# A change to a kernel

A Trainium2 kernel in raw Bass. Each change is traced through the code before it is run; then its result is given, and at the end why.

## The inputs

From the reference program:

~~~python
D_MODEL = 1024
BATCH = 1
SEQ = 512
DEPTH = 2
CHUNK = 64
Q_BLOCK = 128
EPS = 1e-6
NEG_INF = -1e30
MLA_HEADS = 8
QK_NOPE = 64
QK_ROPE = 32
V_HEAD = 64
Q_LORA = 256
KV_LORA = 128
ROPE_THETA = 10000.0
MLA_WIDTH = MLA_HEADS * V_HEAD
POOL_WINDOWS = (2, 4, 8, 16)
POOL_GROUPS = 4
POOL_GROUP_DIM = 64
POOL_WIDTH = POOL_GROUPS * POOL_GROUP_DIM
POOL_MAX_WIN = 16
SGU_BLOCK = 128
SGU_GROUPS = 4
SGU_GROUP_DIM = 64
SGU_WIDTH = SGU_GROUPS * SGU_GROUP_DIM
CONV_K = 3
CONV_WIDTH = 256
N_BRANCH = 4
D_FF = ((8 * D_MODEL + 3 * 256 - 1) // (3 * 256)) * 256
IN_SIZES = (Q_LORA, KV_LORA, QK_ROPE, POOL_WIDTH, SGU_WIDTH, SGU_WIDTH,
            CONV_WIDTH, CONV_WIDTH, CONV_WIDTH, N_BRANCH * D_MODEL)
IN_WIDTH = sum(IN_SIZES)
DEPTH_2 = 1
GRID_W = 64
CTX_LEN = 256
NA_HEADS = 8
NA_HEAD_DIM = 64
NA_WIN_ROWS = 8
NA_WIN_COLS = 16
GLA_HEADS = 4
GLA_DK = 64
GLA_DV = 128
GLA_GATE_RANK = 16
GLA_GATE_TAU = 16.0
GLA_LOG_ALPHA_MIN = -1.0
GLA_CHUNK = 64
N_MOD = 6
def setup_inputs(seed=0):
    out = dict(first_inputs(seed))
    for name, value in second_inputs(seed + 1).items():
        if name != "x":
            out[name + "_2"] = value
    return out
def setup_inputs(seed=0):
    import zlib
    import numpy as np
    out = dict(_drawn_inputs(seed))
    spreads = {}
    factors = {'g_cq': 7.263,
     'g_ckv': 4.575,
     'ctx_2': 5.787,
     'c_ctx_2': 3.493,
     'b_mod_2': 6.276,
     'norm1_g_2': 8.0,
     'norm2_g_2': 8.0,
     'na_q_norm_g_2': 8.0,
     'na_k_norm_g_2': 8.0,
     'na_rpb_2': 8.0,
     'gla_w_alpha_2': 6.223,
     'gla_b_alpha_2': 4.224,
     'gla_norm_g_2': 8.0,
     'w_branch_na_2': 2.981}
    for name, (base, spread) in spreads.items():
        noise = np.random.default_rng([zlib.crc32(name.encode()), seed]).standard_normal(out[name].shape)
        drawn = base * np.exp(spread * noise) if base else spread * noise
        out[name] = __import__('jax').numpy.asarray(drawn.astype(out[name].dtype))
    for name, factor in factors.items():
        out[name] = (out[name] * factor).astype(out[name].dtype)
    return out
~~~

## The kernel

This version passes the check below. Parts that the changes do not touch are left out, as marked.

~~~python
import numpy as np
import concourse.bass as bass
from concourse import mybir
from contextlib import ExitStack
F32 = mybir.dt.float32
F32R = mybir.dt.float32r
ALU = mybir.AluOpType
ACT = mybir.ActivationFunctionType
AXX = mybir.AxisListType.X
P, S, D, KT, TT = 128, 512, 1024, 8, 4
DEPTH, HEADS, FT, CTX = 2, 8, 22, 256
EPS = 1e-6
SCALE_MLA = (64 + 32) ** -0.5
# ... lines 14 to 20 stand in the diff
    FIRST_USE[_name] = tuple(_t)
    _t = [a + b for a, b in zip(_t, _n)]
BANK_USES = tuple(_t)
# ... lines 24 to 63 left out
C_IDENT, C_ONES, C_ROPE, C_INV, C_WIN, C_EPS, C_MASKQ, C_MASKK, N_CONST = 0, 128, 256, 768, 800, 802, 803, 931, 1059
class Count:
    def __init__(self, sem):
        self.sem, self.base, self.n, self.outer = sem, 0, 0, []
    def inc(self, ins):
        ins.then_inc(self.sem, 1)
# ... lines 70 to 75 left out
    def leave(self, rounds):
        base, n, per = self.outer.pop()
        assert self.n == per, (self.sem, self.n, per)
        self.base, self.n = base, n + per * rounds
def build(nc, io):
    NB = io["weights"].shape[0]
    ctx = ExitStack()
    with ctx:
        top = [((nc.sbuf_base + 63) // 64) * 64]
        def at(name, shape, offset, dt=F32):
            return nc.alloc_sbuf_tensor_at(name, shape, dt, offset=offset)
# ... lines 87 to 100 left out
        const = keep("const", [P, N_CONST])
# ... lines 102 to 105 left out
        mx, negmax, rowsum, rinv = (keep(n, [P, 4]) for n in ("mx", "negmax", "rowsum", "rinv"))
# ... lines 107 to 115 left out
        q_scale_st = keep("q_scale_st", [P, 2, TT])
        root_o, rroot_o = keep("root_o", [P, 16]), keep("rroot_o", [P, 16])
        totals, decay = keep("totals", [P, 4, 8]), keep("decay", [P, 4, 8])
        phase = top[0]
        def region(start):
            pos = [start]
            def put(name, shape, dt=F32):
                t = at(name, shape, pos[0], dt)
                pos[0] += (nbytes(shape) + 63) // 64 * 64
                assert pos[0] <= nc.sbuf_usable_end, (name, pos[0])
                return t
            return put, pos
        mix, mix_end = region(phase)
# ... lines 129 to 135 stand in the diff
        s2, s4 = early("s2", [P, 2, 16 + S]), early("s4", [P, 2, 16 + S])
        pooled = early("pooled", [P, 2, S])
        cq_raw = early("cq_raw", [P, 3, S])
        s_u, s_v = early("s_u", [P, 2, S]), early("s_v", [P, TT, 256])
        cv_c, cv_b = early("cv_c", [P, 2, S]), early("cv_b", [P, 2, S])
        cv_z = early("cv_z", [P, 2, 2 + S])
        rope_scr = early("rope_scr", [64, 2, S])
        late, late_pos = region(mix_end[0])
# ... lines 144 to 154 stand in the diff
        y = at("y", [P, KT, S], act_hi_at)
        mod_acc = at("mod_acc", [P, 32, P], act_lo_at)
        high, _ = region(rows_pos[0] + 2 * FT * S * 4)
        mod_raw = high("mod_raw", [P, 4, 1024])
        root_row_c, rstd_row_c = rows("root_row_c", [P, CTX]), rows("rstd_row_c", [P, CTX])
# ... lines 160 to 184 left out
        bias = lay("bias", [P, 2, 16, 64], 48)
        na_q, na_k = lay("na_q", [P, S], 56), lay("na_k", [P, 768], 58)
        na_prob, na_prob_t = lay("na_prob", [P, 2, 768], 86), lay("na_prob_t", [P, 2, 6, P], 92)
# ... lines 188 to 195 stand in the diff
            return second[:, start:start + n]
        def mod(group, k, n=1):
            return mod_sb[:, group[0], group[1] + k:group[1] + k + n]
        swap = const[:, C_ROPE:C_ROPE + P]
        ident, ones = const[:, C_IDENT:C_IDENT + P], const[:, C_ONES:C_ONES + P]
        rope = const[:, C_ROPE:C_ROPE + S]
        inv16 = const[:, C_INV:C_INV + 32].rearrange("p (c t) -> p c t", c=2)
        eps = const[:, C_EPS:C_EPS + 1]
# ... lines 204 to 208 left out
        bank = [ctx.enter_context(nc.psum_tensor(f"bank{i}", [P, 512], F32)) for i in range(8)]
        def sem(name):
            return ctx.enter_context(nc.semaphore(name))
        const_loaded, params_loaded = sem("const_loaded"), sem("params_loaded")
        x_loaded = [sem(f"x_loaded{k}") for k in range(KT)]
        raw_loaded = [sem("raw_loaded0"), sem("raw_loaded1")]
        hi_split, blocks_split, blocks_done = sem("hi_split"), sem("blocks_split"), sem("blocks_done")
        bank_free = [sem(f"bank_free{b}") for b in range(8)]
        x_ready = sem("x_ready")
        y_sq, y_sum, root_done, spread_done, bc_done = (sem(n) for n in (
            "y_sq", "y_sum", "root_done", "spread_done", "bc_done"))
        x_sq, x_summed, x_root = sem("x_sq"), sem("x_summed"), sem("x_root")
        t_ready, hi_ready, lo_ready = sem("t_ready"), sem("hi_ready"), sem("lo_ready")
        cq_ss, cq_root, cq_spread, cq_bc, cqn_t, cqn_hi, cqn_lo = (sem(n) for n in (
            "cq_ss", "cq_root", "cq_spread", "cq_bc", "cqn_t", "cqn_hi", "cqn_lo"))
        pooled_ready, sv_root, vn_ready, conv_ready, small_done, sgu_ready, br_hi_ready, br_lo_ready, q_rope_ready, \
            k_rope_ready = (sem(n) for n in (
                "pooled_ready", "sv_root", "vn_ready", "conv_ready", "small_done", "sgu_ready", "br_hi_ready",
# ... lines 227 to 232 stand in the diff
        q_rope_done = sem("q_rope_done")
        k_nope_done, dve_step, stored = sem("k_nope_done"), sem("dve_step"), sem("stored")
        cs_loaded, cs_ready, mod_used, mods_done, mod_ready = (sem(n) for n in (
            "cs_loaded", "cs_ready", "mod_used", "mods_done", "mod_ready"))
        mod_loaded = [sem(f"mod_loaded{j}") for j in range(4)]
        g_pre_loaded, ident_placed = sem("g_pre_loaded"), sem("ident_placed")
        ctx_loaded, second_loaded, part_done = sem("ctx_loaded"), sem("second_loaded"), sem("part_done")
        swap_loaded = sem("swap_loaded")
        ctx_squared, ctx_ss, ctx_root, ctx_t, ctx_hi, ctx_lo = (sem(n) for n in ("ctx_squared", "ctx_ss", "ctx_root", "ctx_t", "ctx_hi", "ctx_lo"))
        neg_ready, exp_ready, ln_ready, totals_ready, decay_ready, exps_ready, exp_step, exps_done, kend_ready, \
            qk_ready = (sem(n) for n in (
                "neg_ready", "exp_ready", "ln_ready", "totals_ready", "decay_ready", "exps_ready", "exp_step",
                "exps_done", "kend_ready", "qk_ready"))
        k_rope_2, q_rope_2, k_root, k_spread, q_root, o_root, o_spread, att_ready, y_t, y_hi_ready, y_lo_ready = (
            sem(n) for n in ("k_rope_2", "q_rope_2", "k_root", "k_spread", "q_root", "o_root", "o_spread", "att_ready",
                             "y_t", "y_hi_ready", "y_lo_ready"))
        bias_loaded = [sem("bias_loaded0"), sem("bias_loaded1")]
        na_staged, na_scored, na_negmax, na_prob_ready, na_turned, na_prob_t_ready, na_pv, bias_used = (
            sem(n) for n in ("na_staged", "na_scored", "na_negmax", "na_prob_ready", "na_turned", "na_prob_t_ready",
                             "na_pv", "bias_used"))
        k_squares = sem("k_squares")
# ... lines 254 to 262 left out
        def use(stage, b, k, l):
            return BANK_USES[b] * l + FIRST_USE[stage][b] + k
# ... lines 265 to 294 left out
        def _(pool):
            def split(b, j):
# ... lines 297 to 299 left out
                nc.gpsimd.tensor_tensor(w_lo[:, j, :], w_raw[:, j, :], w_hi[:, j, :].bitcast(F32),
                                        ALU.subtract).then_inc(blocks_split, 1)
# ... lines 302 to 317 left out
        def _(pe):
# ... lines 319 to 330 left out
            def free(b, n):
                pe.wait_ge(bank_free[b], n + 1)
            def y_norm_sums(n):
                nc.tensor.transpose(bank[7][:, P:2 * P], ident, ident).then_inc(ident_placed, 1)
# ... lines 335 to 397 left out
            def ffn(b0, lo0, ordinal, down_ordinal, f0, odd=0, norm=None):
# ... lines 399 to 408 left out
                with pe.Fori(0, 2) as i:
                    for m in range(4):
                        free(m, down_ordinal(m) + i)
                        for part in range(3):
                            pe.wait_ge(f_lo_ready, f0 + 2 + (16 if part < 2 else FT))
                            block_product(b0 + 2 * FT + 12 * i + 3 * m + part, bank[m][:, :], (3 * m + part + odd) % 2,
# ... lines 415 to 426 stand in the diff
                        for j in range(2):
# ... lines 428 to 435 stand in the diff
                                last = product(bank[2 + j][:, :], (3 * pr + odd) % 2, 4 * j + k, at_hi[:, k, :],
                                               at_lo[:, k, :], k == 0, k == 3)
                        last.then_inc(blocks_done, 1)
            def w_out(l, b_out, which, at, odd=0):
                _, _, _, _, m_hi, m_lo, _ = at
                for m in range(KT):
                    free(m % 4, which("out", m % 4, m // 4, l))
# ... lines 443 to 452 left out
            with pe.Fori(0, DEPTH) as l:
# ... lines 454 to 466 left out
                for u, b in ((4, B_PIN[0]), (5, B_PIN[1]), (6, B_SU), (7, B_SU + 1)):
# ... lines 468 to 470 left out
                    if u == 5:
                        for v in range(3):
                            pe.wait_ge(bank_free[v], use("early", v, 0, l) + 2)
# ... lines 474 to 544 left out
                with pe.Fori(0, HEADS // 2) as i:
                    for s in range(2):
                        h = 8 * l + 2 * i + s
                        b0 = BL * l + B_HEAD + 8 * i + 4 * s
                        def nth(b, k):
                            return use("head", b, (2 if b < 3 else 1) * (2 * i + s) + k, l)
# ... lines 551 to 565 stand in the diff
                                last = nc.tensor.transpose(bank[4 + kt][:, (qt - kt) * P:(qt - kt) * P + P],
                                                           prob[:, at_p:at_p + P], ident)
                            last.then_inc(prob_turned, 1)
                        pe.wait_ge(br_lo_ready, 6 * l + 6)
                        take(b0 + 3)
                        for j in range(3):
                            free(j, nth(j, 1))
                            for k in range(2):
# ... lines 574 to 587 stand in the diff
                y_norm_spread(2 * l)
                ffn(BL * l + B_FFN, 16 * l + 8, lambda b: use("ffn", b, 0, l), lambda b: use("down", b, 0, l), FT * l,
                    norm=2 * l + 1)
# ... lines 591 to 697 left out
            def keys_turned(p):
                for d in range(2):
                    c = 2 * d + p
                    keys = la if d == 0 else cum
# ... lines 702 to 866 left out
        def _(act):
            run = nc.scalar.activation
            def evacuated(u, l):
                act.wait_ge(bank_free[u % 4], use("early", u % 4, u // 4, l) + 2)
            def rows_out(n, b0, per):
                run(root[:, 4:5], ones[:, 0:1], ACT.Sqrt)
                for t in range(KT):
# ... lines 874 to 877 left out
                    if t == KT - 1:
                        act.wait_ge(y_sum, 8 * n + 8 + 2)
                        run(root[:, 0:4], bank[7][:, 0:4], ACT.Sqrt, bias=eps, scale=1.0 / D).then_inc(root_done, 1)
                    run(y[:, t, :], bank[m][:, :], ACT.Copy).then_inc(bank_free[m], 1)
# ... lines 882 to 886 left out
            def x_norm(n):
                act.wait_ge(x_summed, 8 * n + 8 + 2)
                run(root_row, bank[7][:, :], ACT.Sqrt, bias=eps, scale=1.0 / D).then_inc(x_root, 1)
            def apply_hi(l):
                for k in range(KT):
                    act.wait_ge(t_ready, 8 * l + k + 1)
                    run(act_hi[:, k, :], tmp[:, k % 4, :], ACT.Copy).then_inc(hi_ready, 1)
            def ffn(b0, ordinal, f0):
                with act.Fori(0, FT // 2) as i:
                    for j in range(2):
# ... lines 897 to 899 left out
                        run(f_hi[:, 2 * i + j, :], tmp[:, 2 + j, :], ACT.Copy).then_inc(f_hi_ready, 1)
            def ffn_scaled(b0, ordinal, f0):
                with act.Fori(0, FT // 2) as i:
                    for j in range(2):
                        act.wait_ge(bank_free[2 * j], ordinal(2 * j) + i + 2)
                        run(tmp[:, j, :], tmp[:, j, :], ACT.Silu).then_inc(silu_done, 1)
                        act.wait_ge(f_ready, f0 + 2 * i + j + 1)
# ... lines 907 to 915 stand in the diff
                        for j in range(2):
                            act.wait_ge(blocks_done, b0 + j + 1)
                            act.wait_ge(bank_free[2 + j], which("bra", 2 + j, 2 * i + pr, l) + 1)
                            run(gates[:, j, :], bank[j][:, :], ACT.Sigmoid).then_inc(bank_free[j], 1)
                        for j in range(2):
                            m = 4 * i + 2 * pr + j
                            act.wait_ge(mrg_ready, 8 * l + m + 1)
                            run(m_hi[:, m, :], tmp[:, 2 + j, :], ACT.Copy).then_inc(mrg_hi_ready, 1)
            act.dma_start(const[:, :], io["const"]).then_inc(const_loaded, 16)
# ... lines 925 to 931 left out
            with act.Fori(0, DEPTH) as l:
# ... lines 933 to 939 left out
                for u in (4, 5):
                    act.wait_ge(blocks_done, BL * l + B_PIN[u - 4] + 1)
                    run(pin[:, u - 4, 16:], bank[u % 4][:, :], ACT.Copy).then_inc(bank_free[u % 4], 1)
                act.wait_ge(cq_ss, l + 1)
                run(root_c[:, 0:4], bank[7][:, 0:4], ACT.Sqrt, bias=eps, scale=1.0 / 256)
                run(root_c[:, 4:8], bank[7][:, 4:8], ACT.Sqrt, bias=eps, scale=1.0 / 128).then_inc(cq_root, 1)
                for u in (6, 7):
                    act.wait_ge(blocks_done, BL * l + B_SU + u - 5)
                    run(s_u[:, u - 6, :], bank[u % 4][:, :], ACT.Copy).then_inc(bank_free[u % 4], 1)
                act.wait_ge(blocks_done, BL * l + B_SV + 2)
                for tt in range(TT):
                    run(cv_b[:, tt // 2, tt % 2 * 256:tt % 2 * 256 + 256], bank[tt][:, 0:256], ACT.Square, accum_out=ss_v[:, tt:tt + 1])
                    run(s_v[:, tt, :], bank[tt][:, 0:256], ACT.Copy).then_inc(bank_free[tt], 1)
                for u in range(8, 12):
                    evacuated(u, l)
                run(root_v[:, :], ss_v[:, :], ACT.Sqrt, bias=eps, scale=1.0 / 256).then_inc(sv_root, 1)
                for j in range(3):
                    act.wait_ge(cqn_t, 3 * l + j + 1)
                    run(br_hi[:, j, :], cq_raw[:, j, :], ACT.Copy).then_inc(cqn_hi, 1)
                for u in (12, 13):
                    act.wait_ge(blocks_done, BL * l + B_CVC + u - 11)
                    run(cv_c[:, u % 2, :], bank[u % 4][:, :], ACT.Copy).then_inc(bank_free[u % 4], 1)
                act.wait_ge(blocks_done, BL * l + B_UQN + 1)
                for m in range(4):
                    u = 16 + m
                    run(q_nope[:, m, :], bank[u % 4][:, :], ACT.Copy).then_inc(bank_free[u % 4], 1)
                for u in (20, 21):
                    act.wait_ge(blocks_done, BL * l + B_CVB + u - 19)
                    run(cv_b[:, u % 2, :], bank[u % 4][:, :], ACT.Copy).then_inc(bank_free[u % 4], 1)
                for m in range(4):
                    u = K_NOPE_USE[m]
                    act.wait_ge(k_nope_done, 4 * l + m + 1)
                    run(k_nope[:, m, :], bank[u % 4][:, :], ACT.Copy).then_inc(bank_free[u % 4], 1)
# ... lines 973 to 977 left out
                for j in range(2):
                    act.wait_ge(conv_ready, 2 * l + j + 1)
                    run(br_hi[:, 4 + j, :], tmp[:, j, :], ACT.Copy).then_inc(br_hi_ready, 1)
                for c in range(2):
# ... lines 982 to 986 left out
                    run(br_hi[:, c, :], tmp[:, 2 + c, :], ACT.Copy).then_inc(br_hi_ready, 1)
                for c in range(2):
                    act.wait_ge(sgu_ready, 4 * l + 2 * c + 2)
                    run(br_hi[:, 2 + c, :], s_u[:, c, :], ACT.Copy).then_inc(br_hi_ready, 1)
                with act.Fori(0, HEADS // 2) as i:
                    for s in range(2):
                        h = 8 * l + 2 * i + s
                        b0 = BL * l + B_HEAD + 8 * i + 4 * s
                        def sigmoid(j):
                            act.wait_ge(blocks_done, b0 + j + 1)
                            run(gate[:, j, :], bank[j][:, :], ACT.Sigmoid).then_inc(bank_free[j], 1)
# ... lines 998 to 1001 left out
                        for qt in range(TT):
                            keys, at_p = (qt + 1) * P, qt * (qt + 1) // 2 * P
                            act.wait_ge(negmax_ready, 4 * h + qt + 1)
                            run(prob[:, at_p:at_p + keys], bank[4 + qt][:, 0:keys], ACT.Exp,
                                bias=negmax[:, qt:qt + 1], scale=SCALE_MLA,
                                accum_out=rowsum[:, qt:qt + 1]).then_inc(prob_ready, 1)
                        sigmoid(1)
# ... lines 1009 to 1016 stand in the diff
                    act.wait_ge(x_ready, 16 * l + 8 + k + 1)
                    run(act_hi[:, k, :], resid[:, k, :], ACT.Copy, scale=col(G_PRE_FFN, k)).then_inc(hi_ready, 1)
# ... lines 1019 to 1021 left out
                ffn_scaled(BL * l + B_FFN, lambda b: use("ffn", b, 0, l), FT * l)
# ... lines 1023 to 1031 left out
            run(root_row_c[:, :], bank[6][:, 0:CTX], ACT.Sqrt, bias=eps, scale=1.0 / D).then_inc(ctx_root, 1)
# ... lines 1033 to 1078 left out
            for j, c in enumerate((0, 2, 1, 3)):
                start, end = (cum, la) if c < 2 else (la, cum)
                act.wait_ge(exps_ready, j + 1)
                run(k_inv[:, c, :], start[:, c, 0:S], ACT.Exp, scale=-1.0).then_inc(exp_step, 1)
# ... lines 1083 to 1124 left out
            for h in range(4):
                act.wait_ge(y_t, h + 1)
                run(y_hi[:, h, :], o_gla[:, h, :], ACT.Copy).then_inc(y_hi_ready, 1)
            with act.Fori(0, 2) as i:
                for pr in range(2):
                    b0 = B2_NA + 6 * i + 3 * pr
                    for s in range(2):
# ... lines 1132 to 1139 left out
                        def turned_out(qt):
# ... lines 1141 to 1144 left out
                            run(na_prob_t[:, qt % 2, 4:6, :].rearrange("p t k -> p (t k)"),
                                bank[5 + 2 * (qt % 2)][:, 0:CTX], ACT.Copy).then_inc(na_prob_t_ready, 1)
# ... lines 1147 to 1173 left out
        def _(dve):
# ... lines 1175 to 1177 left out
            def did(ins):
                step.inc(ins)
                dve.wait_ge(step.sem, step.value())
# ... lines 1181 to 1192 left out
            def y_norm(n):
# ... lines 1194 to 1196 left out
                v.tensor_tensor(spread[:, 0:4, :], bank[7][:, P:2 * P].unsqueeze(1).to_broadcast([P, 4, P]),
                                rroot[:, 0:4].unsqueeze(2).to_broadcast([P, 4, P]), ALU.mult).then_inc(spread_done, 1)
# ... lines 1199 to 1203 left out
            def x_norm(n):
                dve.wait_ge(step.sem, x_norm_later(n))
# ... lines 1206 to 1218 left out
            def add_rows(gains, x0, then=None):
# ... lines 1220 to 1226 left out
                for k in range(KT):
                    following = scaled(k + 1) if k < KT - 1 else None
                    dve.wait_ge(step.sem, there)
# ... lines 1230 to 1235 left out
            def ffn_scaled(rstd_there, b0, ordinal, f0):
                with dve.Fori(0, FT // 2) as i:
                    for j in range(2):
                        dve.wait_ge(blocks_done, b0 + 4 * i + 2 * j + 1)
                        dve.wait_ge(f_lo_ready, f0 + 2 * i + j + 1)
                        dve.wait_ge(step.sem, rstd_there)
# ... lines 1242 to 1250 left out
                        v.tensor_tensor(f_lo[:, 2 * i + j, :], tmp[:, 2 + j, :], f_hi[:, 2 * i + j, :].bitcast(F32),
                                        ALU.subtract).then_inc(f_lo_ready, 1)
            def ffn(b0, ordinal, f0):
                with dve.Fori(0, FT // 2) as i:
                    for j in range(2):
# ... lines 1256 to 1259 left out
                            .then_inc(bank_free[2 * j + 1], 1)
                        dve.wait_ge(f_hi_ready, f0 + 2 * i + j + 1)
                        v.tensor_tensor(f_lo[:, 2 * i + j, :], tmp[:, 2 + j, :], f_hi[:, 2 * i + j, :].bitcast(F32),
# ... lines 1263 to 1272 stand in the diff
                        for j in range(2):
                            m = 4 * i + 2 * pr + j
                            n = which("bra", 2 + j, 2 * i + pr, l)
                            dve.wait_ge(blocks_done, b0 + 3)
                            dve.wait_ge(bank_free[j], which("bra", j, 2 * i + pr, l) + 2)
# ... lines 1278 to 1283 left out
                        for j in range(2):
                            m = 4 * i + 2 * pr + j
                            dve.wait_ge(mrg_hi_ready, 8 * l + m + 1)
                            v.tensor_tensor(m_lo[:, m, :], tmp[:, 2 + j, :], m_hi[:, m, :].bitcast(F32),
                                            ALU.subtract).then_inc(mrg_lo_ready, 1)
            def modulation(l, t):
                for u in range(3 * t, 3 * t + 3):
# ... lines 1291 to 1293 left out
                    for k in (2 * j, 2 * j + 1):
                        raw = mod_raw[:, j, k % 2 * 512:k % 2 * 512 + 512]
                        for who in ((1, 0) if g == 0 else (0,)):
                            sums, to = bank[4 + who][:, :], (8 * g if who == 0 else 24) + 4 * half
                            if k > 0:
                                dve.wait_ge(step.sem, mod_there[who])
# ... lines 1300 to 1303 left out
                            else:
                                ins = v.scalar_tensor_tensor(sums, raw, cs[:, who, k:k + 1], bank[4 + who][:, :],
# ... lines 1306 to 1308 left out
                    dve.wait_ge(step.sem, mod_there[0])
# ... lines 1310 to 1314 left out
            v.memset(mx[:, :], 0.0).then_inc(acc_ready, 1)
# ... lines 1316 to 1323 left out
            for j in range(2):
                v.memset(negmax[:, j:j + 1], 0.0).then_inc(f_lo_ready, 1)
                v.memset(rinv[:, j:j + 1], 0.0).then_inc(mrg_lo_ready, 1)
# ... lines 1327 to 1332 left out
            with dve.Fori(0, DEPTH) as l:
                step.enter(l, PER_LAYER)
                dve.wait_ge(x_ready, 16 * l + 8)
                def evacuated(u):
                    dve.wait_ge(bank_free[u % 4], use("early", u % 4, u // 4, l) + 2)
# ... lines 1338 to 1340 left out
                did(v.memset(w_sgu[64:128, :, 0:64], 0.0))
                v.memset(pin[:, :, 0:16], 0.0)
                did(v.memset(cv_z[:, :, 0:2], 0.0))
                dve.wait_ge(blocks_done, BL * l + B_KR[1] + 1)
                v.tensor_tensor(rope_scr[0:32, 0, :], bank[3][0:32, :], rope[0:32, :], ALU.mult)
                v.tensor_tensor(rope_scr[0:32, 1, :], bank[3][64:96, :], rope[64:96, :], ALU.mult)\
                    .then_inc(bank_free[3], 1)
                evacuated(3)
# ... lines 1349 to 1354 stand in the diff
                for u in (4, 5):
                    evacuated(u)
                did(v.tensor_tensor(s2[:, :, 1:], pin[:, :, 1:], pin[:, :, :-1], ALU.add))
                did(v.tensor_tensor(s4[:, :, 3:], s2[:, :, 3:], s2[:, :, 1:-2], ALU.add))
                did(v.tensor_tensor(s2[:, 1, 7:], s4[:, 1, 7:], s4[:, 1, 3:-4], ALU.add))
                did(v.tensor_tensor(s4[:, 1, 15:], s2[:, 1, 15:], s2[:, 1, 7:-8], ALU.add))
# ... lines 1361 to 1432 left out
                with dve.Fori(0, HEADS // 2) as i:
# ... lines 1434 to 1437 left out
                    for s in range(2):
                        h = 8 * l + 2 * i + s
# ... lines 1440 to 1445 stand in the diff
                        for qt in range(TT):
                            dve.wait_ge(scored, 4 * h + qt + 1)
                            did(v.tensor_reduce(mx[:, qt:qt + 1], bank[4 + qt][:, 0:(qt + 1) * P], AXX, ALU.max))
# ... lines 1449 to 1459 stand in the diff
                            n = use("head", j, 2 * (2 * i + s) + 1, l)
                            dve.wait_ge(bank_free[j], n + 1)
                            if j == 0:
                                dve.wait_ge(acc_ready, h + 1)
                            dst = acc[:, m, :] if j == 0 else tmp[:, j, :]
                            v.tensor_tensor(dst, gate[:, j, :], bank[j][:, :], ALU.mult).then_inc(bank_free[j], 1)
                            dve.wait_ge(bank_free[j], n + 2)
                            if j == 1:
                                did(v.tensor_tensor(acc[:, m, :], acc[:, m, :], tmp[:, j, :], ALU.add))
# ... lines 1469 to 1479 stand in the diff
                y_squares(2 * l)
                for m in range(4):
                    dve.wait_ge(bank_free[m], use("out", m, 0, l) + 3)
                y_norm(2 * l)
                def rows_low(k):
                    dve.wait_ge(hi_ready, 8 * (2 * l + 1) + k + 1)
                    v.scalar_tensor_tensor(act_lo[:, k, :], resid[:, k, :], col(G_PRE_FFN, k),
                                           act_hi[:, k, :].bitcast(F32), ALU.mult, ALU.subtract).then_inc(lo_ready, 1)
# ... lines 1488 to 1492 left out
                for m in range(4):
                    dve.wait_ge(bank_free[m], use("down", m, 0, l) + 3)
# ... lines 1495 to 1510 left out
            def apply_mod(a, gain, shift):
                def low(k):
                    dve.wait_ge(hi_ready, 8 * a + k + 1)
                    v.scalar_tensor_tensor(act_lo[:, k, :], tmp[:, k % 4, :], mod(shift, k),
                                           act_hi[:, k, :].bitcast(F32), ALU.add, ALU.subtract).then_inc(lo_ready, 1)
# ... lines 1516 to 1529 left out
            for k in range(KT):
                dve.wait_ge(ctx_hi, k + 1)
                v.scalar_tensor_tensor(hc_lo[:, k, :], ctx_n[:, k, :], mod(M_SHIFT1C, k),
                                       hc_hi[:, k, :].bitcast(F32), ALU.add, ALU.subtract).then_inc(ctx_lo, 1)
# ... lines 1534 to 1579 left out
            for r in range(3):
                v.tensor_copy(spread[:, :, :].rearrange("p j (s c) -> p (j s) c", s=2),
                              rroot_k[:, 16 * r:16 * r + 16].unsqueeze(2).to_broadcast([P, 16, 64])).then_inc(k_spread, 1)
# ... lines 1583 to 1602 left out
            for p in range(2):
                if p == 1:
                    ready(dve, "o1")
                for d in range(2):
# ... lines 1607 to 1612 left out
                    for n in order:
# ... lines 1614 to 1617 left out
                        ins = v.scalar_tensor_tensor(
# ... lines 1619 to 1662 left out
            for h in range(4):
                dve.wait_ge(y_hi_ready, h + 1)
                ins = v.tensor_tensor(y_lo[:, h, :], o_gla[:, h, :], y_hi[:, h, :].bitcast(F32), ALU.subtract)
# ... lines 1666 to 1668 left out
            with dve.Fori(0, 2) as i:
                step.enter(i, NA_STEPS)
                for pr in range(2):
# ... lines 1672 to 1674 left out
                    v.tensor_copy(q_scale_st[:, :, :].rearrange("p s t -> p (s t)"), q_scale_pairs[:, 2 * i + pr, :])\
                        .then_inc(na_staged, 1)
                    dve.wait_ge(na_staged, 2 * i + pr + 1)
                    for s in range(2):
                        h = 4 * i + 2 * pr + s
                        dve.wait_ge(bias_loaded[s], 32 * i + 16 * pr + 16)
# ... lines 1681 to 1698 stand in the diff
                                for j, b in ((0, 2), (1, 0)):
                                    m = 4 * i + 2 * pr + j
                                    dve.wait_ge(blocks_done, b0 + 3)
# ... lines 1702 to 1843 left out
def constants():
# ... lines 1845 to 1851 left out
    t = np.arange(16)
    for g, w in enumerate((2, 4, 8, 16)):
        rows = slice(64 * (g % 2), 64 * (g % 2) + 64)
# ... lines 1855 to 1862 stand in the diff
    from concourse.bass_utils import run_bass_kernel_spmd
    a = {k: np.asarray(v) for k, v in inputs.items()}
    arrays = {
# ... lines 1866 to 1868 left out
        "const": constants(),
        "ctx": a["ctx_2"][0].T.reshape(KT, P, CTX).transpose(1, 0, 2),
# ... lines 1871 to 1885 left out
~~~

## The check

Each version is built for the chip and then run in the instruction-level simulator with its race detector on. The run must end, and the outputs must be finite and agree with the reference within bounds. A version can fail by a data race, a semaphore race, a deadlock, NaN or inf, wrong values, a read of memory that it has not written, or a refusal by the build. The simulator fills memory that was never written with NaN and refuses most reads of bytes that still belong to an earlier tile.

## Change 1, to the kernel above

~~~diff
--- before.py
+++ after.py
@@ -14,7 +14,7 @@
 BL = 140
 B_CQ, B_KR, B_PIN, B_SU, B_SV, B_CVC, B_CVX, B_CVB = 0, (3, 5), (4, 6), 7, 9, 11, 13, 16
 B_UQN, B_UQR, B_UKV, B_HEAD, B_BRA, B_OUT, B_FFN, B_DOWN = 15, 18, 19, 20, 52, 64, 72, 116
-USES = [("early", (10, 10, 10, 10)), ("head", (16, 16, 16, 8)), ("turn", (1, 1, 1, 1)), ("bra", (4, 4, 4, 4)),
+USES = [("early", (10, 10, 10, 10)), ("head", (16, 16, 16, 4)), ("bra", (4, 4, 4, 4)),
         ("out", (2, 2, 2, 2)), ("ffn", (11, 11, 11, 11)), ("down", (2, 2, 2, 2))]
 FIRST_USE, _t = {}, [0, 0, 0, 0]
 for _name, _n in USES:
@@ -129,7 +129,7 @@
         q_nope, k_nope = mix("q_nope", [P, 4, S]), mix("k_nope", [P, 4, S])
         v_tok = mix("v_tok", [P, TT, 8, 64])
         q_rope = mix("q_rope", [64, 4, S])
-        k_st = mix("k_st", [96, 2, S])
+        k_st = mix("k_st", [100, 2, S])
         br_hi, br_lo = mix("br_hi", [P, 6, S], F32R), mix("br_lo", [P, 6, S], F32R)
         early, _ = region(mix_end[0])
         pin = early("pin", [P, 2, 16 + S])
@@ -144,11 +144,12 @@
         acc = late("acc", [P, KT, S])
         gate = late("gate", [P, 3, S])
         mrg_at = late_pos[0]
-        q_st = late("q_st", [96, 2, S])
-        prob, prob_t = late("prob", [P, 1280]), late("prob_t", [P, 1280])
-        o_tok = late("o_tok", [P, TT, S])
+        prob, prob_t = late("prob", [P, 1280]), late("prob_t", [P, 2, 1280])
+        v_st = late("v_st", [P, TT, 2, 64])
+        q_st = at("q_st", [100, 2, S], (nc.sbuf_usable_end - 4096) // 64 * 64)
+        oa_hi, oa_lo = at("oa_hi", [P, 4, S], phase, F32R), at("oa_lo", [P, 4, S], phase + 8192, F32R)
         merge, _ = region(mrg_at)
-        mrg_hi, mrg_lo = at("mrg_hi", [P, KT, S], phase, F32R), merge("mrg_lo", [P, KT, S], F32R)
+        mrg_hi, mrg_lo = at("mrg_hi", [P, KT, S], phase + 16384, F32R), merge("mrg_lo", [P, KT, S], F32R)
         rows, rows_pos = region(phase)
         f_hi = at("f_hi", [P, FT, S], rows_pos[0], F32R)
         f_lo = at("f_lo", [P, FT, S], rows_pos[0] + FT * S * 4, F32R)
@@ -188,8 +189,9 @@
         gate_2 = lay("gate_2", [P, 3, S], 98)
         o_hi, o_lo = lay("o_hi", [P, 4, S], 0, F32R), lay("o_lo", [P, 4, S], 8, F32R)
         mrg_hi_2, mrg_lo_2 = lay("mrg_hi_2", [P, KT, S], 40, F32R), lay("mrg_lo_2", [P, KT, S], 56, F32R)
-        merge_1 = (br_hi, br_lo, gate, acc, mrg_hi, mrg_lo, o_tok)
+        merge_1 = (oa_hi, oa_lo, gate, acc, mrg_hi, mrg_lo, None)
         merge_2 = (o_hi, o_lo, gate_2, acc_2, mrg_hi_2, mrg_lo_2, o_tok_2)
+        v_pairs = v_tok[:, :, :, :].rearrange("p t (m s) d -> p t m (s d)", s=2)
         v_na_heads = v_na[:, :, :].rearrange("p t (h d) -> p t h d", h=8)
         q_scale_pairs = q_scale[:, :, :].rearrange("p (m s) t -> p m (s t)", s=2)
         def sec(start, n=1):
@@ -227,6 +229,7 @@
                 "br_lo_ready", "q_rope_ready", "k_rope_ready"))
         staged, scored, negmax_ready, prob_ready, prob_turned, prob_t_ready, pv_done, acc_ready = (sem(n) for n in (
             "staged", "scored", "negmax_ready", "prob_ready", "prob_turned", "prob_t_ready", "pv_done", "acc_ready"))
+        prob_normed, oa_hi_ready, masks_ready = sem("prob_normed"), sem("oa_hi_ready"), sem("masks_ready")
         turned, turn_hi, mrg_ready, mrg_hi_ready, mrg_lo_ready = (sem(n) for n in (
             "turned", "turn_hi", "mrg_ready", "mrg_hi_ready", "mrg_lo_ready"))
         silu_done, f_ready, f_hi_ready, f_lo_ready = (sem(n) for n in ("silu_done", "f_ready", "f_hi_ready", "f_lo_ready"))
@@ -415,12 +418,14 @@
                                           f_hi, f_lo, range(8 * part, min(8 * part + 8, FT)), part == 0, part == 2)
             def merging(l, b_bra, which, at, odd=0):
                 at_hi, at_lo, _, _, _, _, rows_in = at
-                pe.wait_ge(bank_free[3], which("turn", 3, 0, l) + 1)
-                for f in range(4):
-                    free(f, which("turn", f, 0, l))
-                    for tt in range(TT):
-                        last = nc.tensor.transpose(bank[f][:, tt * P:tt * P + P], rows_in[:, tt, f * P:f * P + P], ident)
-                    last.then_inc(turned, 1)
+                if rows_in is not None:
+                    pe.wait_ge(bank_free[3], which("turn", 3, 0, l) + 1)
+                    for f in range(4):
+                        free(f, which("turn", f, 0, l))
+                        for tt in range(TT):
+                            last = nc.tensor.transpose(bank[f][:, tt * P:tt * P + P], rows_in[:, tt, f * P:f * P + P],
+                                                       ident)
+                        last.then_inc(turned, 1)
                 with pe.Fori(0, 2) as i:
                     for pr in range(2):
                         b0 = b_bra + 6 * i + 3 * pr
@@ -428,8 +433,11 @@
                             free(j, which("bra", j, 2 * i + pr, l))
                             full(b_bra + 6 * i + 3 * pr + j, bank[j][:, :], (3 * pr + j + odd) % 2)
                         take(b0 + 2)
-                        for f in range(4):
-                            pe.wait_ge(bank_free[f], which("turn", f, 0, l) + 2)
+                        if rows_in is not None:
+                            for f in range(4):
+                                pe.wait_ge(bank_free[f], which("turn", f, 0, l) + 2)
+                        else:
+                            pe.wait_ge(bank_free[3], which("head", 3, 3, l) + 2)
                         for j in range(2):
                             free(2 + j, which("bra", 2 + j, 2 * i + pr, l))
                             for k in range(4):
@@ -551,15 +559,18 @@
                         free(0, nth(0, 0))
                         full(b0, bank[0][:, :], 0)
                         pe.wait_ge(staged, h + 1)
+                        if s == 0:
+                            pe.wait_ge(masks_ready, 2 * l + 2)
+                        else:
+                            pe.wait_ge(prob_t_ready, 4 * h)
                         for qt in range(TT):
-                            out, keys = bank[4 + qt], (qt + 1) * P
-                            mm(out[:, 0:keys], q_st[:, s, qt * P:keys], k_st[:, s, 0:keys], start=True, stop=False)
-                            mm(out[:, qt * P:keys], const[0:1, C_MASKQ:C_MASKQ + P], const[0:1, C_MASKK:C_MASKK + P],
-                               start=False, stop=True).then_inc(scored, 1)
+                            keys = (qt + 1) * P
+                            mm(bank[4 + qt][:, 0:keys], q_st[:, s, qt * P:keys], k_st[:, s, 0:keys],
+                               start=True, stop=True).then_inc(scored, 1)
                         for j in (1, 2):
                             free(j, nth(j, 0))
                             full(b0 + j, bank[j][:, :], j % 2)
-                        pe.wait_ge(prob_ready, 4 * h + 4)
+                        pe.wait_ge(prob_normed, h + 1)
                         for kt in range(TT):
                             for qt in range(kt, TT):
                                 at_p = qt * (qt + 1) // 2 * P + kt * P
@@ -574,14 +585,14 @@
                                 last = product(bank[j][:, :], 1, 2 * j + k, br_hi[:, 2 * j + k, :],
                                                br_lo[:, 2 * j + k, :], k == 0, k == 1)
                         last.then_inc(blocks_done, 1)
-                        free(3, nth(3, 0))
-                        pe.wait_ge(prob_t_ready, 4 * h + 4)
-                        for qt in range(TT):
-                            for kt in range(qt + 1):
-                                at_t = (kt * TT - kt * (kt - 1) // 2 + qt - kt) * P
-                                last = mm(bank[3][:, qt * 64:qt * 64 + 64], prob_t[:, at_t:at_t + P],
-                                          v_tok[:, kt, 2 * i + s, :], start=(kt == 0), stop=(kt == qt))
-                        last.then_inc(pv_done, 1)
+                    free(3, use("head", 3, i, l))
+                    pe.wait_ge(prob_t_ready, 32 * l + 8 * i + 8)
+                    for kt in range(TT):
+                        at_t = (kt * TT - kt * (kt - 1) // 2) * P
+                        for s in range(2):
+                            last = mm(bank[3][64 * s:64 * s + 64, kt * P:S], v_st[:, kt, s, :],
+                                      prob_t[:, s, at_t:at_t + (TT - kt) * P], start=(kt == 0), stop=(kt == TT - 1))
+                    last.then_inc(pv_done, 1)
                 merging(l, BL * l + B_BRA, use, merge_1)
                 w_out(l, BL * l + B_OUT, use, merge_1)
                 y_norm_sums(2 * l)
@@ -907,9 +918,10 @@
                         run(f_hi[:, 2 * i + j, :], tmp[:, 2 + j, :], ACT.Copy).then_inc(f_hi_ready, 1)
             def merging(l, b_bra, which, at):
                 at_hi, _, gates, _, m_hi, _, _ = at
-                for f in range(4):
-                    act.wait_ge(turned, 4 * l + f + 1)
-                    run(at_hi[:, f, :], bank[f][:, :], ACT.Copy).then_inc(turn_hi, 1)
+                if at[6] is not None:
+                    for f in range(4):
+                        act.wait_ge(turned, f + 1)
+                        run(at_hi[:, f, :], bank[f][:, :], ACT.Copy).then_inc(turn_hi, 1)
                 with act.Fori(0, 2) as i:
                     for pr in range(2):
                         b0 = b_bra + 6 * i + 3 * pr
@@ -1009,8 +1021,10 @@
                         sigmoid(2)
                         for kt, at_t in ((1, 512), (2, 896)):
                             act.wait_ge(prob_turned, 4 * h + kt + 1)
-                            run(prob_t[:, at_t:at_t + (TT - kt) * P], bank[4 + kt][:, 0:(TT - kt) * P],
+                            run(prob_t[:, s, at_t:at_t + (TT - kt) * P], bank[4 + kt][:, 0:(TT - kt) * P],
                                 ACT.Copy).then_inc(prob_t_ready, 1)
+                    act.wait_ge(pv_done, 4 * l + i + 1)
+                    run(oa_hi[:, i, :], bank[3][:, :], ACT.Copy).then_inc(oa_hi_ready, 1)
                 merging(l, BL * l + B_BRA, use, merge_1)
                 rows_out(2 * l, BL * l + B_OUT, 1)
                 for k in range(KT):
@@ -1263,10 +1277,11 @@
                                         ALU.subtract).then_inc(f_lo_ready, 1)
             def merging(l, b_bra, which, at):
                 at_hi, at_lo, gates, sums, m_hi, m_lo, _ = at
-                for f in range(4):
-                    dve.wait_ge(turn_hi, 4 * l + f + 1)
-                    v.tensor_tensor(at_lo[:, f, :], bank[f][:, :], at_hi[:, f, :].bitcast(F32), ALU.subtract)\
-                        .then_inc(bank_free[f], 1)
+                if at[6] is not None:
+                    for f in range(4):
+                        dve.wait_ge(turn_hi, f + 1)
+                        v.tensor_tensor(at_lo[:, f, :], bank[f][:, :], at_hi[:, f, :].bitcast(F32), ALU.subtract)\
+                            .then_inc(bank_free[f], 1)
                 with dve.Fori(0, 2) as i:
                     for pr in range(2):
                         b0 = b_bra + 6 * i + 3 * pr
@@ -1349,6 +1364,12 @@
                 for s in range(2):
                     last = v.tensor_tensor(k_st[64:96, s, :], rope_scr[0:32, 0, :], rope_scr[0:32, 1, :], ALU.add)
                 last.then_inc(k_rope_ready, 1)
+                for st, row in ((q_st, C_MASKQ), (k_st, C_MASKK)):
+                    for s in range(2):
+                        last = v.tensor_tensor(st[96:100, s, :].rearrange("p (b t) -> p b t", b=TT),
+                                               const[96:100, 96:100].unsqueeze(2).to_broadcast([4, TT, P]),
+                                               const[96:100, row:row + P].unsqueeze(1).to_broadcast([4, TT, P]), ALU.mult)
+                    last.then_inc(masks_ready, 1)
                 dve.wait_ge(cq_root, l + 1)
                 did(v.reciprocal(rroot_c[:, :], root_c[:, :]))
                 v.tensor_copy(spread[:, :, :], rroot_c[:, :].unsqueeze(2).to_broadcast([P, 8, P])).then_inc(cq_spread, 1)
@@ -1440,6 +1461,8 @@
                         b0 = BL * l + B_HEAD + 8 * i + 4 * s
                         half = slice(64 * s, 64 * s + 64)
                         m = 2 * i + s
+                        if s == 0:
+                            v.tensor_copy(v_st[:, :, :, :].rearrange("p t s d -> p t (s d)"), v_pairs[:, :, i, :])
                         v.tensor_copy(q_st[64:96, s, :], q_rope[32 * s:32 * s + 32, i, :])
                         v.tensor_copy(q_st[0:64, s, :], q_nope[half, i, :])
                         v.tensor_copy(k_st[0:64, s, :], k_nope[half, i, :]).then_inc(staged, 1)
@@ -1449,11 +1472,14 @@
                             v.tensor_scalar(negmax[:, qt:qt + 1], mx[:, qt:qt + 1], -SCALE_MLA, None, ALU.mult)\
                                 .then_inc(negmax_ready, 1)
                         dve.wait_ge(prob_ready, 4 * h + 4)
-                        dve.wait_ge(bank_free[3], use("head", 3, 2 * i + s, l) + 1)
                         did(v.reciprocal(rinv[:, :], rowsum[:, :]))
+                        for qt in range(TT):
+                            rows_q = prob[:, qt * (qt + 1) // 2 * P:(qt + 1) * (qt + 2) // 2 * P]
+                            last = v.tensor_scalar(rows_q, rows_q, rinv[:, qt:qt + 1], None, ALU.mult)
+                        last.then_inc(prob_normed, 1)
                         for kt, at_t in ((0, 0), (3, 1152)):
                             dve.wait_ge(prob_turned, 4 * h + kt + 1)
-                            v.tensor_copy(prob_t[:, at_t:at_t + (TT - kt) * P], bank[4 + kt][:, 0:(TT - kt) * P])\
+                            v.tensor_copy(prob_t[:, s, at_t:at_t + (TT - kt) * P], bank[4 + kt][:, 0:(TT - kt) * P])\
                                 .then_inc(prob_t_ready, 1)
                         dve.wait_ge(blocks_done, b0 + 4)
                         for j in range(3):
@@ -1469,11 +1495,9 @@
                             if j == 2:
                                 v.tensor_tensor(acc[:, m, :], acc[:, m, :], tmp[:, j, :], ALU.add)\
                                     .then_inc(acc_ready, 1)
-                        dve.wait_ge(pv_done, h + 1)
-                        v.tensor_tensor(o_tok[:, :, :].rearrange("p t (h d) -> p t h d", h=8)[:, :, m, :],
-                                        bank[3][:, 0:256].rearrange("p (t d) -> p t d", t=TT),
-                                        rinv[:, :].unsqueeze(2).to_broadcast([P, TT, 64]), ALU.mult)\
-                            .then_inc(bank_free[3], 1)
+                    dve.wait_ge(oa_hi_ready, 4 * l + i + 1)
+                    v.tensor_tensor(oa_lo[:, i, :], bank[3][:, :], oa_hi[:, i, :].bitcast(F32), ALU.subtract)\
+                        .then_inc(bank_free[3], 1)
                     step.leave(HEADS // 2)
                 merging(l, BL * l + B_BRA, use, merge_1)
                 dve.wait_ge(mrg_lo_ready, 8 * l + 8 + 2)
@@ -1681,18 +1705,18 @@
                         did(v.tensor_tensor(bias[:, s, :, :], bias[:, s, :, :],
                                             sec(S_COL, 64).unsqueeze(1).to_broadcast([P, 16, 64]), ALU.add))
                         for qt in range(TT):
-                            prob, scale = na_prob[:, qt % 2, :], q_scale_st[:, s, qt:qt + 1]
+                            row, scale = na_prob[:, qt % 2, :], q_scale_st[:, s, qt:qt + 1]
                             dve.wait_ge(na_scored, 4 * h + qt + 1)
                             dve.wait_ge(na_turned, 4 * h + qt + 1)
                             ins = v.scalar_tensor_tensor(
-                                prob[:, 0:S].rearrange("p (u k) -> p u k", u=8),
+                                row[:, 0:S].rearrange("p (u k) -> p u k", u=8),
                                 bank[4 + 2 * (qt % 2)][:, :].rearrange("p (u k) -> p u k", u=8), scale,
                                 bias[:, s, 7 - 2 * qt:15 - 2 * qt, :], ALU.mult, ALU.add)
                             if qt == 3:
                                 ins.then_inc(bias_used, 1)
                                 dve.wait_ge(bias_used, h + 2)
-                            did(v.tensor_scalar(prob[:, S:], bank[5 + 2 * (qt % 2)][:, 0:CTX], scale, None, ALU.mult))
-                            did(v.tensor_reduce(mx[:, qt:qt + 1], prob, AXX, ALU.max))
+                            did(v.tensor_scalar(row[:, S:], bank[5 + 2 * (qt % 2)][:, 0:CTX], scale, None, ALU.mult))
+                            did(v.tensor_reduce(mx[:, qt:qt + 1], row, AXX, ALU.max))
                             v.tensor_scalar(negmax[:, qt:qt + 1], mx[:, qt:qt + 1], -1.0, None, ALU.mult)\
                                 .then_inc(na_negmax, 1)
                             if s == 1 and qt == 3:
@@ -1855,8 +1879,8 @@
         c[rows, C_INV + 16 * (g // 2):C_INV + 16 * (g // 2) + 16] = 1.0 / np.minimum(t + 1, w)
         c[rows, C_WIN + g // 2] = 1.0 / w
     c[:, C_EPS] = EPS
-    c[0, C_MASKQ:C_MASKQ + 64] = -1e30
-    c[0, C_MASKK + 64:C_MASKK + 128] = 1.0
+    c[96:100, C_MASKQ:C_MASKQ + 64] = -1e30
+    c[96:100, C_MASKK + 64:C_MASKK + 128] = 1.0
     return c
 def kernel(**inputs):
     from concourse import bacc
~~~

### Trace

1. The hunks in order.
- USES: head bank 3 goes 8 to 4; "turn" goes.
- `k_st` becomes [100,2,S].
- Late region: `q_st` [100,2,S] moves to the top of SBUF, `prob_t` doubles, `v_st` is new, `o_tok` goes, `oa_hi`/`oa_lo` sit at `phase` and +8192, `mrg_hi` at +16384.
- `merge_1` carries `oa_*` and None; `v_pairs` is a view.
- New semaphores `prob_normed`, `oa_hi_ready`, `masks_ready`.
- PE merging: transposes conditional, else a bank 3 wait.
- PE head: 100-row scores, waits changed, PV once per pair into bank 3.
- ACT/DVE merging conditional, waits `f + 1`.
- ACT: `prob_t[:, s]`, `oa_hi` copy.
- DVE: mask rows, `v_st`, normalising, `oa_lo`.
- NA: `prob` renamed `row`. Constants: masks in rows 96:100.

2. Bank 3 ordinals. Each pair has one `free(3, use("head", 3, i, l))` and one DVE `.then_inc(bank_free[3], 1)` after `oa_lo`. That is 4 per layer, matching the table. With early at 10, layer 0 gives ordinals 10, 11, 12, 13. Pair 0 waits for 11 and its release makes 12; pair 3 waits for 14 and its release makes 15. Merging waits `use("head", 3, 3, l) + 2` = 15, and "bra" on bank 3 starts at ordinal 14 and waits for 15. These agree. Banks 0 to 2 keep 16 uses and lose one turn use together with its increment.

3. "turn" no longer exists in `FIRST_USE`. Does `use("turn", ...)` still run? For `merge_1`, `rows_in` is None and all PE references are skipped. The second merge passes its own `which`. Only that merge now increments `turned` and `turn_hi`, so `f + 1` takes values 1 to 4, starting from 0. Closed for the printed users.

4. Space and overlays relative to `phase`. Mix is 8192·4 + 4096 + 2·12288 = 61440. Early adds 4224·3 + 4096 + 6144 + 4·4096 + 4160 + 4096 = 47552, ending at 108992. Late: `acc` to 77824, `gate` to 83968, `prob` to 89088, `prob_t` to 99328, `v_st` to 101376. That is shorter than early, so no new limit arises.
`q_st` starts at the floor64 of end−4096. The early assert gives end ≥ 108992, so `q_st` starts at or above 104896, exactly where `rope_scr` begins. Can an early buffer then destroy mask rows 96:100? Only `rope_scr` could overlap, and it has 64 partitions. `cv_z` ends at 104896. Closed.

5. Other overlays. `oa_hi[:, i]` covers exactly `q_nope[:, i]`, and `oa_lo[:, i]` covers `k_nope[:, i]`. Both halves were copied by DVE before `staged` for s = 1, and PV comes after that, so ACT writes later than those reads. Pair i+1 reads slot i+1, which is intact.
`mrg_hi` covers `v_tok` and `q_rope`, last read by DVE in pair 3; ACT writes it after `mrg_ready`. `mrg_lo`, 83968 to 100352, covers `prob`, `prob_t` and part of `v_st`; DVE reaches it after the last `oa_hi_ready`, hence after PV.
`f_hi` slots 8 to 15 cover `mrg_hi`, but PE finishes the out products before the FFN products that feed them.
`mod_raw` may touch the top area (it ends at 106496). Its load conditions are left out, but it also lies on `mrg_lo`, which lives until w_out.

6. Mask algebra. `const[96:100, 96:100]` is four rows of identity, so row 96+r holds the mask only in token block r. The contraction over rows 96:99 gives `maskq[tq]*maskk[tk]` only where the blocks agree. That is −1e30 for queries 0:64 against keys 64:128 of a diagonal block, the same as the removed second matmul. Off the diagonal it gives zeros of either sign. No NaN arises, since −1e30 is finite.
Both inputs and the output start at partition 96, one quadrant, so the two-SBUF-input hang described by the Trainium skill's VectorE page does not apply. The last instruction of each pair increments: 2 per layer, and PE waits `2 * l + 2`. `const` was already read by the rope lines above.

7. Banks 4 to 7. The old per-head wait on `prob_t_ready` before PV is gone from s = 0. What stops scores of the next head from overwriting turned probabilities? For s = 1, PE waits `4 * h`; at h = 1 that is 4, all four evacuations of head 0. For pair 1, s = 0, the preceding PV waited for 8. For pair 3 of layer 1, PV waits 32+24+8 = 64. The following head's increments need its transposes, so they cannot fill the count early.

8. Normalising. DVE waits `prob_ready` 4h+4, then runs `did(v.reciprocal(...))`, which waits before `rinv` serves as scalar. Slices are 0:128, 128:384, 384:768, 768:1280, exact. In-place addresses are identical, so split ports do no harm. `prob_normed` increments once per head and PE waits h+1; this also carries ACT's score reads to PE. ACT rewrites `prob` only after the next head's `scored`, behind the transposes in PE order.
The count of `did` calls is unchanged, so `step.leave` agrees.

9. PV. `at_t` = 0, 512, 896, 1152, matching all evacuation offsets. Output `bank[3][64*s:64*s+64, kt*P:S]` has width 512, 384, 256, 128 against right-hand widths (4−kt)·128, equal. Does s = 1's start destroy s = 0's sum? The Trainium skill's PSUM page clears written bits per bank and 32-partition quadrant: s = 0 owns quadrants 0 and 1, s = 1 owns 2 and 3. kt = 0 sets all 512 columns; later parts add. `stop` covers only the last 128 columns, but the flag has no hardware effect by that page. Two column tiles in one bank are allowed, both with all 128 rows, and start 64 with M = 64 is a legal column position.
The result row 64s+d is head 2i+s, the layout formerly made by transposing `o_tok`.

10. `v_st` moves the read of `v_tok` from PE to DVE. Who orders DVE after the writer? The evacuation lines are left out. If ACT writes it before its head loop, DVE's `br_lo` work needs ACT's later `br_hi_ready` increments, and ACT is strict FIFO; PE's wait `br_lo_ready` 6l+6 shows that all six halves exist before a head's branch products. The DVE waits themselves are unseen. `v_st` is written ahead of the instruction incrementing `staged`, and its overwrite in pair i+1 follows `oa_hi_ready`, which follows `pv_done`. The early tenants `cv_b` and `cv_z` are conv inputs consumed by then.

11. Bank 3 readers. ACT waits `pv_done` 4l+i+1 and copies; DVE waits `oa_hi_ready` 4l+i+1 and subtracts with one PSUM input; PE waits for the release. No two touch the bank together.
Cycle test: PE's PV needs both halves of `prob_t`, which need transposes and sigmoids of blocks already issued. DVE's s = 1 staging no longer needs PV. No cycle.

12. Python scope. DVE now reads `prob` from the enclosing function. A later local assignment would break that, and it is renamed to `row`. ACT indexes `at[6]` with the tuple in hand.

13. Weighing: no fault was found in the printed lines. The riskiest new access is DVE's read of `v_pairs` at the start of a pair, ordered through the unseen `br_hi_ready` wait. Next is the mask row storage of `q_st`, closed by the 64-partition `rope_scr`. The forecast is a pass, with the remainder on unseen `v_tok` and `mod_raw` lines.

Verdict before the run: it passes the check (chance of passing: 84 in 100).

### Result

The version passed the check. It also gave the right result on a Trainium2 chip.

## Why change 1 passed

A near version failed with a data race:

~~~text
PsumBankConflict: PSUM bank conflict (core 0): PE WRITE(bank5) and the earlier Activation READ(bank5) both use PSUM bank 5, partitions 0-31, and nothing orders them: the earlier instruction is Activation instruction #78 and engine PE is only synchronized with Activation instructions through #77.
Prior Instruction I-6198 : ACT Activation wait:S[prob_turned]>=R[Activation_tmp_6177] out=[dt.float32@prob_t_110_set+512:[[2560, 128], [1, 384]]] in=[dt.float32@bank5_set:[[512, 128], [1, 384]], 0, 1, 0] func=ActivationFunctionType.Copy  update:S[prob_t_ready]++1
[cut]
~~~

From that version to this one:

~~~diff
--- before.py
+++ after.py
@@ -562,4 +562,6 @@
                         if s == 0:
                             pe.wait_ge(masks_ready, 2 * l + 2)
+                        else:
+                            pe.wait_ge(prob_t_ready, 4 * h)
                         for qt in range(TT):
                             keys = (qt + 1) * P
~~~

The change moves PV out of the head loop. The old per-head `pe.wait_ge(prob_t_ready, 4 * h + 4)` stood before each head's PV, so in PE order it also held back the next head's scores, which overwrite banks 4 to 7. Now `pe.wait_ge(prob_t_ready, 32 * l + 8 * i + 8)` runs once per pair. It protects s = 0 of the next pair but not s = 1 within a pair.

The added branch `pe.wait_ge(prob_t_ready, 4 * h)` covers that gap. At h = 1 it needs 4: two evacuations by ACT (kt 1, 2) and two by DVE (kt 0, 3). Head 1 cannot supply any early, because its transposes come later on PE.

The near version lacks exactly this branch. Its message names an ACT Copy of 384 columns from bank 5 to `prob_t` at +512, the kt = 1 evacuation. The offset has no added 1280, so it is the s = 0 slot. PE was ordered only through Activation #77, and the read is #78. The PE write is likely the qt = 1 score of the s = 1 head. The rule that two engines on one bank and quadrant need an order comes from the message and the Trainium skill's PSUM page. The near version's behaviour on a chip: not run.

The trace in hindsight. The forecast was right. Step 7 decided it: it asked what stops the next head's scores from overwriting turned probabilities, and closed s = 1 with `4 * h` and s = 0 with the preceding PV wait. Step 10 rested on left-out lines: which engine writes `v_tok`, and what DVE waits for before `v_pairs`. Step 5 left the load conditions of `mod_raw` open. The pass leaves no reported race or unwritten read there in the simulator, and the separate chip run gave right values, though that alone proves no ordering. Step 13 ranked `v_pairs` riskiest; the near run demonstrates the bank reuse instead.

To carry over. When a consumer is moved from every iteration to every second one, list what its removed wait also protected in queue order, here the reuse of banks 4 to 7, and check that each remaining iteration still has a wait covering all evacuations.
